# A change to a kernel

A Trainium2 kernel in raw Bass. Each change is traced through the code before it is run; then its result is given, and at the end why.

## The inputs

From the reference program:

~~~python
D_MODEL = 2048
BATCH = 1
SEQ = 256
DEPTH = 1
N_MEM = 256
NORM_EPS = 1e-6
NEG_INF = -1e30
A_HEADS = 12
A_KV_HEADS = 4
A_HEAD_DIM = 64
A_WIDTH = A_HEADS * A_HEAD_DIM
A_KV_WIDTH = A_KV_HEADS * A_HEAD_DIM
WINDOW = 128
BLOCK = 128
ROPE_THETA = 10000.0
R_HEADS = 12
R_HEAD_DIM = 64
R_WIDTH = R_HEADS * R_HEAD_DIM
DECAY_LORA = 64
ICLR_LORA = 64
N_DIR = 2
GN_EPS = 64e-5
R_SHIFT_WIDTH = 3 * R_WIDTH + N_DIR * DECAY_LORA + N_DIR * ICLR_LORA
X_HEADS = 4
X_HEAD_DIM = 128
X_WIDTH = X_HEADS * X_HEAD_DIM
N_BRANCH = 3
IN_WIDTH = (2 * A_WIDTH + 2 * A_KV_WIDTH + R_SHIFT_WIDTH + R_WIDTH
            + 2 * X_WIDTH + N_BRANCH * D_MODEL)
_first_inputs = first_inputs
_narrow_inputs = first_inputs
N_META = 16
POOL_WIDTH = D_MODEL
POOL_WINDOWS = (2, 4, 8, 16)
POOL_GROUPS = len(POOL_WINDOWS)
POOL_GROUP_DIM = POOL_WIDTH // POOL_GROUPS
LRU_WIDTH = D_MODEL
LRU_HEAD_DIM = 256
LRU_HEADS = LRU_WIDTH // LRU_HEAD_DIM
CONV_WIDTH = 4
LRU_C = 8.0
D_FF = 4 * D_MODEL
def setup_inputs(seed=0):
    out = dict(first_inputs(seed))
    for name, value in second_inputs(seed + 1).items():
        if name != "x":
            out[name + "_2"] = value
    for name, value in third_inputs(seed + 2).items():
        if name != "x":
            out[name + "_3"] = value
    return out
def setup_inputs(seed=0):
    import zlib
    import numpy as np
    out = dict(_drawn_inputs(seed))
    spreads = {}
    factors = {'meta_tokens_2': 8.0,
     'norm1_g_2': 8.0,
     'w_in_2': 3.139,
     'pool_w_2': 3.396,
     'pool_scale_2': 8.0,
     'conv_w_2': 64.0,
     'conv_b_2': 64.0,
     'gate_a_w_2': 64.0,
     'gate_a_b_2': 64.0,
     'gate_x_w_2': 64.0,
     'gate_x_b_2': 64.0,
     'lru_lambda_2': 64.0,
     'w_out_2': 3.13,
     'norm2_g_2': 64.0,
     'ln1_b_3': 2.698}
    for name, (base, spread) in spreads.items():
        noise = np.random.default_rng([zlib.crc32(name.encode()), seed]).standard_normal(out[name].shape)
        drawn = base * np.exp(spread * noise) if base else spread * noise
        out[name] = __import__('jax').numpy.asarray(drawn.astype(out[name].dtype))
    for name, factor in factors.items():
        out[name] = (out[name] * factor).astype(out[name].dtype)
    return out
~~~

## The kernel

This version passes the check below. Parts that the changes do not touch are left out, as marked.

~~~python
import numpy as np
import concourse.bass as bass
from concourse import mybir
from contextlib import ExitStack
P = 128
D = 2048
KT = D // P
T = 256
META = 16
TM = META + T
NB = T // P
HALF = KT // 2
# ... lines 13 to 15 left out
A_T = A_HEADS * HD // P
# ... lines 17 to 23 left out
X_T = X_HEADS
# ... lines 25 to 55 left out
ATTN_FIRST = 4
# ... lines 57 to 85 left out
CONSTS = [("ident", 128), ("ones", 128), ("bdones", 128), ("rot", 128), ("istack", 64),
          ("cos", 256), ("sin", 256), ("amask", 512), ("incl_up", 128), ("head_up", 64), ("head_lo", 64),
# ... lines 88 to 94 left out
def constants():
# ... lines 96 to 109 left out
    cos, sin = (np.tile(fn(ang).astype(f), (4, 1)) for fn in (np.cos, np.sin))
# ... lines 111 to 118 left out
    table = {
        "ident": np.eye(P), "ones": np.ones((P, P)), "bdones": same, "rot": rot,
        "istack": (s[:, None] == np.arange(CH)[None, :]), "cos": cos, "sin": sin,
# ... lines 122 to 140 left out
def need(eng, steps, name, it=None):
    eng.wait_ge(steps.sem, steps.at(name, it))
# ... lines 143 to 173 left out
def build(nc, stream, consts, params, w2, a2, wgu, memT, xT, metaT, out):
# ... lines 175 to 178 left out
    with ctx:
# ... lines 180 to 250 left out
        def wide_tile(pe, tile, moving, before=None):
# ... lines 252 to 428 left out
                act.wait_ge(pre_sem, tile.local(1, 1))
                nc.scalar.activation(dst[:, tile.local()], tmp[:, tile.t % 2], func).then_inc(out_sem, 1)
            run_tiles(act, phase, 2, body)
        def act_split_phase(act, phase, hooks=None, peel=1, ahead=None, between=None):
            def body(tile):
                hooked(tile, ahead)
                split_hi(act, tile.later(), (0,))
                hooked(tile, between)
                split_hi(act, tile.later(), (1,))
                hooked(tile, hooks)
            run_tiles(act, phase, 2, body, peel=0 if hooks is None and between is None else peel)
        pad = [at(f"pad{b}", Z + K * 26 + b * 1088, [P, T + 2]) for b in range(2)]
        sh = [at(f"sh{b}", Z + K * 26 + 2176 + b * 1024, [P, T]) for b in range(2)]
        sa = at("sa", Z + 38 * K, [P, 2, T])
        pads_zero, shift_copied, shift_step, agate_pre, agate_out = (
            sem(n) for n in ("pads_zero", "shift_copied", "shift_step", "agate_pre", "agate_out"))
        def beside(k):
            kind, m = ATTN_TILES[k]
            return Tile(FIRST["attn"], k), kind, m, sum(x[0] == kind for x in ATTN_TILES[:k])
        def act_beside(act, tiles):
            for k in tiles:
                tile, kind, m, n = beside(k)
                split_hi(act, tile.later(), (0,))
                if kind == "silu":
                    act.wait_ge(agate_pre, n + 1)
                    nc.scalar.activation(sg[:, m], sa[:, n % 2], ACT.Silu).then_inc(agate_out, 1)
                split_hi(act, tile.later(), (1,))
        def dve_beside(v, tiles, units=(0, 1)):
            for k in tiles:
                tile, kind, m, n = beside(k)
                tile_done(v, tile)
                psum = banks[tile.parity][:, 0:T]
                if kind == "silu":
                    if n >= 2:
                        v.wait_ge(agate_out, n - 1)
                    nc.vector.tensor_tensor(sa[:, n % 2], psum, x_norm.rstd[:], ALU.mult).then_inc(agate_pre, 1)
                    split_lo(v, tile.later())
                    continue
                if n == 0:
                    for b in range(2):
                        nc.vector.memset(pad[b][:], 0.0).then_inc(pads_zero, 1)
                    v.wait_ge(pads_zero, 2)
                p, s = pad[n % 2], sh[n % 2]
                nc.vector.tensor_tensor(p[:, 1:T + 1], psum, x_norm.rstd[:], ALU.mult).then_inc(shift_copied, 1)
                v.wait_ge(shift_copied, n + 1)
                nc.vector.tensor_tensor(s[:], p[:, 0:T], p[:, 2:T + 2], ALU.add).then_inc(shift_step, 1)
                v.wait_ge(shift_step, 3 * n + 1)
                nc.vector.scalar_tensor_tensor(s[:], s[:], 0.5, p[:, 1:T + 1], ALU.mult, ALU.subtract).then_inc(shift_step, 1)
                v.wait_ge(shift_step, 3 * n + 2)
                nc.vector.scalar_tensor_tensor(rkv[:, m], s[:], col("mu", m), p[:, 1:T + 1], ALU.mult, ALU.add).then_inc(shift_step, 1)
                split_lo(v, tile.later(), units)
        def pe_beside(pe, tiles):
            for k in tiles:
                tile = beside(k)[0]
                if k < 2:
                    pe.wait_ge(mem_out, COUNT["mem_kv"] - 1 + k)
                else:
                    _, kind, _, n = beside(k - 2)
                    pe.wait_ge(agate_pre if kind == "silu" else shift_copied, n + 1)
                full_tile(pe, tile, hx)
        def unit_tiles(u):
            first = ATTN_BEFORE + sum(len(x) for x in ATTN_UNITS[:u])
            return list(range(first, first + len(ATTN_UNITS[u])))
        sq_at = at("sq_at", B + 32 * K, [P, 16, T])
        rs_at = sq_at
        rope_tmp = [at(f"rope_tmp{b}", B + (122, 130)[b] * K, [P, 2, T]) for b in range(2)]
        vtok = at("vtok", Z + 32 * K, [P, NB, KV_T * P])
        vmtok = at("vmtok", Z + 34 * K, [P, NB, X_T * P])
        U_ALL = range(A_T + X_T)
        sc = [at(f"sc{b}", Z + 4 * K * b, [P, 4, T]) for b in range(2)]
        pr = [at(f"pr{b}", Z + 8 * K + 4 * K * b, [P, 4, T]) for b in range(2)]
        pt = [at(f"pt{b}", Z + 16 * K + 4 * K * b, [P, 4, T]) for b in range(2)]
        mx = at("mx", Z + 24 * K, [P, 10, 4])
        ngm = at("ngm", Z + 24 * K + 160, [P, 10, 4])
        sm = at("sm", Z + 24 * K + 320, [P, 10, 4])
        es = at("es", Z + 24 * K + 480, [P, 10, 4])
        rd = at("rd", Z + 24 * K + 640, [P, 10, 4])
        at_src = [(pl, k) for k in range(12)] + [(mkv, k) for k in range(4)]
        at_g = ["q_g"] * 6 + ["k_g"] * 2 + ["xq_g"] * 4 + ["xk_g"] * 4
        def exp_names(u):
# ... lines 509 to 523 stand in the diff
                     + ["sc0"] + [n for u in U_ALL for n in (f"sc{u + 1}", f"tr{u}", f"pv{u}") if n != f"sc{len(U_ALL)}"])
        def heads(u):
            return [(HD * h, HD, b) for h in range(2) for b in range(NB)] if u < A_T else [(0, P, b) for b in range(NB)]
        def sc_bank(u, h):
            return banks[2 + h] if u < A_T else banks[2 + u % 2]
        def pt_bank(u, h):
            return banks[4 + h] if u < A_T else banks[4 + u % 2]
        def pv_bank(u):
            return banks[6 + u % 2]
        STAT_BANK = [3, 4, 5, 6, 7, 3, 4, 5]
        VT_BANK, VM_BANK, ROT_BANK = 5, (6, 5), (2, 3, 7, 6)
        def act_squares(act, k):
            if k < 2:
                act.wait_ge(plain_out, (8, 12)[k])
                tiles = pl[:, 0:8] if k == 0 else pl[:, 8:12]
            else:
                act.wait_ge(mem_out, X_T)
                tiles = mkv[:, 0:X_T]
            at_a.done(nc.scalar.activation(sq_at[:, (0, 8, 12)[k]:(8, 12, 16)[k]], tiles, ACT.Square), f"sq{k}")
        def pe_stats(pe, which):
            for b in which:
                need(pe, at_a, "sq0" if b < 4 else "sq1" if b < 6 else "sq2")
                if b >= 5:
                    need(pe, at_a, f"std{b - 5}")
                at_p.done(nc.tensor.matmul(banks[STAT_BANK[b]][:], const("bdones" if b < 4 else "ones"), sq_at[:, 2 * b:2 * b + 2],
                                           start=True, stop=True), f"stat{b}")
        def act_roots(act, which):
            for b in which:
                need(act, at_p, f"stat{b}")
                dim = HD if b < 4 else P
                at_a.done(nc.scalar.activation(rs_at[:, 2 * b:2 * b + 2], banks[STAT_BANK[b]][:].rearrange("p (a t) -> p a t", a=2),
                                               ACT.Sqrt, bias=EPS, scale=1.0 / dim), f"std{b}")
        def dve_factors(v, which):
            for b in which:
                need(v, at_a, f"std{b}")
                at_v.done(nc.vector.reciprocal(rs_at[:, 2 * b:2 * b + 2], rs_at[:, 2 * b:2 * b + 2]), f"rstd{b}")
        def dve_normed(v, first, last, name):
            need(v, at_v, f"rstd{last // 2 - 1}")
            for k, ((buf, c), g) in list(enumerate(zip(at_src, at_g)))[first:last]:
                ins = nc.vector.scalar_tensor_tensor(buf[:, c], buf[:, c], col(g, 0), rs_at[:, k], ALU.mult, ALU.mult)
            at_v.done(ins, name)
# ... lines 565 to 570 stand in the diff
                need(act, at_p, f"vm{b}")
                at_a.done(nc.scalar.activation(vmtok[:, b], banks[VM_BANK[b]][:], ACT.Copy), f"vm{b}")
                act_beside(act, [1 + b])
            act_beside(act, range(3, ATTN_FIRST))
            def exps(u):
                need(act, at_v, f"neg{u}")
                if u >= 2:
                    need(act, at_p, f"tr{u - 2}")
                for n in range(len(heads(u))):
                    src = sc[u % 2][:, n] if u < A_T else sc_bank(u, 0)[:, T * n:T * n + T]
                    last = nc.scalar.activation(pr[u % 2][:, n], src, ACT.Exp, bias=ngm[:, u, n:n + 1],
                                                scale=1.0 if u < A_T else P ** -0.5, accum_out=sm[:, u, n:n + 1])
                at_a.done(last, f"ex{u}")
                if u < A_T:
                    need(act, at_v, f"dsk{u}")
                    at_a.done(nc.scalar.activation(es[:, u], es[:, u], ACT.Exp), f"sk{u}")
            exps(0)
            act_beside(act, range(ATTN_FIRST, ATTN_BEFORE))
            for u in U_ALL:
                first, *others = unit_tiles(u)
                act_beside(act, [first])
                act_kk_root(act, u)
                need(act, at_p, f"tr{u}")
                for h in range(2 if u < A_T else 1):
                    last = nc.scalar.activation(pt[u % 2][:, 2 * h:2 * h + 2],
                                                pt_bank(u, h)[:].rearrange("p (b q) -> p b q", b=NB), ACT.Copy)
                at_a.done(last, f"pt{u}")
                if u + 1 < len(U_ALL):
                    exps(u + 1)
                if u in (A_T - 2, A_T - 1):
                    act_kk_squares(act, u - A_T + 2, u)
                if u == len(U_ALL) - 1:
                    act.wait_ge(warm_zero, 1)
                    nc.scalar.activation(tanh_warm[:], tanh_warm[:], ACT.Tanh).then_inc(warmed, 1)
                act_beside(act, others)
                if u == A_T - 1:
                    act_kk_squares(act, 2, A_T)
                    kk_a.done(nc.scalar.activation(rkv[:, 18], rkv[:, 18], ACT.Tanh), "tanh")
        def pe_rotated(pe):
            need(pe, at_v, "norm")
            for b in range(4):
                at_p.done(nc.tensor.matmul(banks[ROT_BANK[b]][:], const("rot"), pl[:, 2 * b:2 * b + 2], start=True, stop=True), f"rot{b}")
# ... lines 613 to 619 stand in the diff
                    o = (b * KV_T + c) * P
                    last = nc.tensor.transpose(banks[VT_BANK][:, o:o + P], pl[:, 12 + c, b * P:b * P + P], const("ident"))
            at_p.done(last, "vt")
            for b in range(NB):
# ... lines 624 to 629 stand in the diff
            pe_beside(pe, range(2, ATTN_FIRST))
            def scores(u):
                if u == A_T:
                    need(pe, at_v, "xnorm")
                if u >= 2:
                    w = u - 1 if u < A_T or u == A_T else u - 2
                    if w < A_T:
                        need(pe, at_v, f"mask{w}")
                    else:
                        need(pe, at_a, f"ex{w}")
                elif u == 1:
                    need(pe, at_v, "mask0")
                for r, n, b in heads(u):
                    q = pl[r:r + n, u if u < A_T else 8 + u - A_T, b * P:b * P + P]
                    k = pl[r:r + n, A_T + u // 3, :] if u < A_T else mkv[:, u - A_T, :]
                    last = nc.tensor.matmul(sc_bank(u, r // HD)[:, b * T:b * T + T], q, k, start=True, stop=True)
                at_p.done(last, f"sc{u}")
            def values(u):
                first, *others = unit_tiles(u)
                pe_kk(pe, u)
                pe_beside(pe, [first])
                need(pe, at_v, f"pr{u}")
                if u >= 1:
                    need(pe, at_a, f"pt{u - 1}")
                for n, (r, _, b) in enumerate(heads(u)):
                    for kb in range(NB):
                        o = kb * T + b * P
                        last = nc.tensor.transpose(pt_bank(u, r // HD)[:, o:o + P], pr[u % 2][:, n, kb * P:kb * P + P], const("ident"))
                at_p.done(last, f"tr{u}")
                pe_beside(pe, others[:1])
                need(pe, at_a, f"pt{u}")
                if u >= 2:
                    need(pe, at_v, f"y{u - 2}")
                if u in KK_UNITS:
                    need(pe, kk_a, f"root{KK_UNITS.index(u)}")
                for h in range(2 if u < A_T else 1):
                    rows = HD if u < A_T else P
                    for kb in range(NB):
                        c = (2 * (u // 3) + h) * HD if u < A_T else (u - A_T) * P
                        v = (vtok if u < A_T else vmtok)[:, kb, c:c + rows]
                        last = nc.tensor.matmul(pv_bank(u)[h * HD:h * HD + rows, 0:T], v, pt[u % 2][:, 2 * h + kb],
# ... lines 671 to 676 stand in the diff
                if u + 1 < len(U_ALL):
                    scores(u + 1)
                values(u)
        def dve_rope(v, which):
            need(v, at_v, "norm")
            for b in which:
                need(v, at_p, f"rot{b}")
                cos, sin = (const(n).unsqueeze(1).broadcast_to([P, 2, T]) for n in ("cos", "sin"))
                two = pl[:, 2 * b:2 * b + 2]
                t2 = rope_tmp[b % 2][:]
                if b >= 2:
                    need(v, at_v, f"rope{b - 2}")
                at_v.done(nc.vector.tensor_tensor(t2, banks[ROT_BANK[b]][:].rearrange("p (a t) -> p a t", a=2), sin, ALU.mult), f"sin{b}")
                at_v.done(nc.vector.tensor_tensor(two, two, cos, ALU.mult), f"cos{b}")
# ... lines 691 to 702 stand in the diff
                    need(v, at_p, f"sc{u}")
                    if u >= 2:
                        need(v, at_a, f"ex{u - 2}")
                    mask = const("amask").rearrange("p (b k) -> p b k", b=NB)
                    for h in range(2):
                        last = nc.vector.scalar_tensor_tensor(
                            sc[u % 2][:, 2 * h:2 * h + 2], sc_bank(u, h)[:].rearrange("p (b k) -> p b k", b=NB),
                            HD ** -0.5, mask, ALU.mult, ALU.add)
                    at_v.done(last, f"mask{u}")
                    need(v, at_v, f"mask{u}")
                    at_v.done(nc.vector.tensor_reduce(mx[:, u], sc[u % 2][:], AX.X, ALU.max), f"max{u}")
                    need(v, at_v, f"max{u}")
                    sink = par[:, PCOL["sink"] + 4 * u:PCOL["sink"] + 4 * u + 4]
                    at_v.done(nc.vector.tensor_tensor(mx[:, u], mx[:, u], sink, ALU.max), f"msk{u}")
                    need(v, at_v, f"msk{u}")
                    at_v.done(nc.vector.tensor_scalar(ngm[:, u], mx[:, u], -1.0, None, ALU.mult), f"neg{u}")
                    need(v, at_v, f"neg{u}")
                    at_v.done(nc.vector.tensor_tensor(es[:, u], sink, ngm[:, u], ALU.add), f"dsk{u}")
                else:
                    need(v, at_p, f"sc{u}")
                    at_v.done(nc.vector.tensor_reduce(mx[:, u, 0:2], sc_bank(u, 0)[:].rearrange("p (b k) -> p b k", b=NB),
                                                      AX.X, ALU.max), f"max{u}")
                    need(v, at_v, f"max{u}")
                    at_v.done(nc.vector.tensor_scalar(ngm[:, u, 0:2], mx[:, u, 0:2], -(P ** -0.5), None, ALU.mult), f"neg{u}")
            def scale(u):
                nb = len(heads(u))
                if u < A_T:
                    need(v, at_a, f"sk{u}")
                    at_v.done(nc.vector.tensor_tensor(sm[:, u], sm[:, u], es[:, u], ALU.add), f"den{u}")
                    need(v, at_v, f"den{u}")
                else:
                    need(v, at_a, f"ex{u}")
                at_v.done(nc.vector.reciprocal(rd[:, u, 0:nb], sm[:, u, 0:nb]), f"rd{u}")
                need(v, at_v, f"rd{u}")
                for n in range(nb):
                    last = nc.vector.tensor_scalar(pr[u % 2][:, n], pr[u % 2][:, n], rd[:, u, n:n + 1], None, ALU.mult)
                at_v.done(last, f"pr{u}")
            def finish(u):
                first, second, *others = unit_tiles(u)
                final = u == len(U_ALL) - 1
                dve_beside(v, [first])
                if u - 2 in KK_UNITS:
                    dve_kk_normed(v, KK_UNITS.index(u - 2))
# ... lines 746 to 751 stand in the diff
                at_v.done(nc.vector.tensor_tensor(sg[:, m], pv_bank(u)[:, 0:T], sg[:, m], ALU.mult), f"y{u}")
                if final:
                    split_lo(v, beside(second)[0].later(), (1,))
                dve_beside(v, others)
            soft(0)
            dve_beside(v, range(ATTN_FIRST, ATTN_BEFORE))
            kk_v.done(nc.vector.tensor_scalar(hw_sb[:], par[:, PCOL["w0"]:PCOL["w0"] + 24], 0.5, None, ALU.mult), "half")
            nc.vector.memset(tanh_warm[:], 0.0).then_inc(warm_zero, 1)
            for u in U_ALL:
                scale(u)
                if u + 1 < len(U_ALL):
                    soft(u + 1)
                if u - 1 in KK_UNITS:
                    dve_kk_inverse(v, KK_UNITS.index(u - 1))
                finish(u)
        kkn = at("kkn", B + 54 * K, [P, PAIRS, T])
        yall = kkn[:].rearrange("p a (c i) -> p a c i", c=NCH)
        v_tok = [at("v_tok0", B + 130 * K + 32, [P, NCH, CH]), at("v_tok1", 48 * K + 4 * N_CONST, [P, NCH, CH])]
        small = B + 60 * K
        ws = [at(f"ws{d}", small + 256 * d, [P, CH]) for d in range(2)]
        sas = [at(f"sas{d}", small + 512 + 256 * d, [P, CH]) for d in range(2)]
        st = [at(f"st{d}", small + 1024 + 512 * d, [P, 2, CH]) for d in range(2)]
        decay = [at(f"decay{d}", o, [P, NCH, CH + 1]) for d, o in enumerate((49 * K + 4 * N_CONST, B + 129 * K))]
        dirs = []
        for d in range(2):
            o = B + 82 * K + 20 * K * d
            w = {}
            for k, n in enumerate(("abd", "rbd", "bbd", "kbd", "mt", "tm", "brt", "btok", "ktok", "nkatv", "kat", "krt", "u", "x")):
                w[n] = at(f"{n}{d}", o + K * k, [P, NCH, CH])
            w["ml"] = {l: at(f"ml{l}_{d}", o + 13 * K + K * l, [P, NCH, CH]) for l in range(1, LEVELS)}
            for n, k in (("e3", 12), ("th", 13), ("s", 15), ("ad", 17), ("bb", 18), ("kd", 19)):
                w[n] = at(f"{n}_{d}", o + K * k, [P, T])
            w["e1"], w["e2"] = decay[d][:, :, 1 - d:CH + 1 - d], decay[d][:, :, d:CH + d]
            w["end"] = decay[d][:, :, CH * (1 - d):CH * (1 - d) + 1]
            dirs.append(w)
        keep = [at("gate0", B + 122 * K, [P, PAIRS, T]), at("gate1", B + 48 * K, [P, PAIRS, T]), rkv[:, PAIRS:2 * PAIRS]]
        gate_kept = sem("gate_kept")
        nrm_kk = at("nrm_kk", B + 48 * K, [P, PAIRS, T])
        THIRDS = range(3)
        KK_UNITS = [A_T - 1 + b for b in THIRDS]
        kk_a = Steps(sem("kk_act"), ["sq0", "root0", "sq1", "sq2", "tanh", "root1", "root2"])
        kk_v = Steps(sem("kk_dve"), ["half", "max0", "inv0", "max1", "inv1", "kk0", "max2", "inv2", "kk1", "kk2"])
        kk_p = Steps(sem("kk_pe"), [f"stat{b}" for b in THIRDS])
        def third(ap, b):
            return ap[:, 2 * b:2 * b + 2]
        def act_kk_squares(act, b, u):
            need(act, at_p, f"sc{2 * b + 1}")
            act.wait_ge(shift_step, 3 * sum(x[0] == "shift" for x in ATTN_TILES[:unit_tiles(u)[0]]))
            for p in (2 * b, 2 * b + 1):
                last = nc.scalar.activation(nrm_kk[:, p], rkv[:, PAIRS + p], ACT.Square, scale=col("k_k", p))
            kk_a.done(last, f"sq{b}")
        def pe_kk(pe, u):
            if u in KK_UNITS:
                b = KK_UNITS.index(u)
                need(pe, at_v, f"y{u - 2}")
                need(pe, kk_a, f"sq{b}")
                kk_p.done(nc.tensor.matmul(pv_bank(u)[:], const("bdones"), third(nrm_kk, b), start=True, stop=True), f"stat{b}")
        def act_kk_root(act, u):
            if u in KK_UNITS:
                b = KK_UNITS.index(u)
                need(act, kk_p, f"stat{b}")
                kk_a.done(nc.scalar.activation(third(nrm_kk, b), pv_bank(u)[:].rearrange("p (a t) -> p a t", a=2), ACT.Sqrt), f"root{b}")
        def dve_kk_inverse(v, b):
            need(v, kk_a, f"root{b}")
            kk_v.done(nc.vector.tensor_scalar(third(nrm_kk, b), third(nrm_kk, b), 1e-12, None, ALU.max), f"max{b}")
            need(v, kk_v, f"max{b}")
            kk_v.done(nc.vector.reciprocal(third(nrm_kk, b), third(nrm_kk, b)), f"inv{b}")
        def dve_kk_normed(v, b):
            need(v, kk_v, f"inv{b}")
            for p in (2 * b, 2 * b + 1):
                last = nc.vector.scalar_tensor_tensor(kkn[:, p], rkv[:, PAIRS + p], col("k_k", p), nrm_kk[:, p], ALU.mult, ALU.mult)
            kk_v.done(last, f"kk{b}")
        LV = range(1, LEVELS)
        ST = range(NCH)
        D2 = range(2)
        rw_o = Steps(sem("rwkv_pool"), [f"{n}{d}" for d in D2 for n in ("kbd", "rbd")]
                     + [f"{n}{d}" for d in D2 for n in (("t1_", "ml1_", "u0_", "u1_") if d == 0 else ("t1_", "ml1_"))]
                     + [f"ml2_{d}" for d in D2] + ["u1_1"] + [f"ml{l}_{d}" for l in LV if l > 2 for d in D2])
        rw_v = Steps(sem("rwkv_dve"), [f"{n}{d}" for d in D2 for n in ("u", "s")] + [f"{n}{d}" for d in D2 for n in ("ad", "bb", "t", "kd")]
                     + [f"{n}{d}" for d in D2 for n in ("abd", "bbd")]
# ... lines 832 to 1088 left out
        def pe_rwkv(pe):
            pe.wait_ge(agate_pre, A_T + X_T)
            pe.wait_ge(in_lora, 48)
            for p in range(PAIRS):
# ... lines 1093 to 1112 left out
                need(pe, at_v, f"y{A_T + X_T - 2}")
# ... lines 1114 to 1117 left out
                need(pe, at_v, f"y{A_T + X_T - 1}")
# ... lines 1119 to 1228 left out
        yhl = [at(f"yhl{k}", o, [P, n, 2, T], R) for k, (o, n) in enumerate(((B + 74 * K, 8), (B + 54 * K, 6), (48 * K + 4 * CCOL["cos"], 2)))]
# ... lines 1230 to 1269 left out
        def dve_gn_early(v, place):
# ... lines 1271 to 1285 left out
            for q in LO_AT.get(place, ()):
# ... lines 1287 to 1442 left out
        def branches(pe, tile, bank, before=None):
# ... lines 1444 to 2120 left out
        def act_gla(act):
# ... lines 2122 to 2181 left out
            for t in range(last):
                split_hi(act, gla_tile(t).later())
                for step in after.get(t, ()):
# ... lines 2185 to 2188 left out
        def dve_gla(v):
# ... lines 2190 to 2269 left out
            for t in range(last + 1):
# ... lines 2271 to 2278 left out
                for step in after.get(t, ()):
                    step()
        def pe_gla(pe):
# ... lines 2282 to 2351 left out
            for t in range(COUNT["gla"]):
# ... lines 2353 to 2357 left out
                for step in after.get(t, ()):
# ... lines 2359 to 2638 left out
        def _(act):
# ... lines 2640 to 2671 left out
            act_plain(act, {0: after_plain0, **{t: with_mem(t, own.get(t, lambda: None)) for t in range(4, 13)}})
# ... lines 2673 to 2700 left out
        def _(v):
# ... lines 2702 to 2714 left out
            late[11] = lambda: (split_mem(14), dve_factors(v, [0]))
            late[12], late[13] = lambda: dve_factors(v, [1]), lambda: dve_factors(v, [2])
            dve_plain(v, late)
            dve_scaled_phase(v, "mem_kv", mem_norm, mkv, mem_out, {0: lambda: mem_norm.dve_rstd(v)}, {0: lambda: dve_factors(v, [3]), 1: lambda: dve_factors(v, [4]), 2: lambda: dve_factors(v, [5]),
                              3: lambda: dve_normed(v, 0, 8, "norm"), 6: lambda: dve_rope(v, (0, 1)), 7: lambda: dve_rope(v, (2, 3)),
# ... lines 2720 to 2820 left out
def params_of(a):
# ... lines 2822 to 2829 left out
    for name, n in PARAMS:
# ... lines 2831 to 2833 left out
        else:
            c = a[named.get(name, name)].reshape(-1)
# ... lines 2836 to 2860 left out
~~~

## The check

Each version is built for the chip and then run in the instruction-level simulator with its race detector on. The run must end, and the outputs must be finite and agree with the reference within bounds. A version can fail by a data race, a semaphore race, a deadlock, NaN or inf, wrong values, a read of memory that it has not written, or a refusal by the build. The simulator fills memory that was never written with NaN and refuses most reads of bytes that still belong to an earlier tile.

## Change 1, to the kernel above

~~~diff
--- before.py
+++ after.py
@@ -509,15 +509,16 @@
             return [f"ex{u}"] * (u < len(U_ALL)) + [f"sk{u}"] * (u < A_T)
         at_a = Steps(sem("attn_act"), ["sq0"] + [f"std{b}" for b in range(4)] + ["sq1", "std4", "std5", "sq2", "std6", "std7", "vt", "vm0", "vm1"]
                      + exp_names(0) + [n for u in U_ALL for n in [f"pt{u}"] + exp_names(u + 1)])
+        CROSS_NORM = {1: ["rstd6"], 2: ["rstd7"], 3: ["xnorm"]}
         def attn_dve_names():
             names = [f"rstd{b}" for b in range(6)] + ["norm"]
-            names += [f"{s}{b}" for b in range(4) for s in ("sin", "cos", "rope")] + ["rstd6", "rstd7", "xnorm"]
+            names += [f"{s}{b}" for b in range(4) for s in ("sin", "cos", "rope")]
             def soft(u):
                 return [f"{s}{u}" for s in (("mask", "max", "msk", "neg", "dsk") if u < A_T else ("max", "neg"))]
             names += soft(0)
             for u in U_ALL:
                 names += ([f"den{u}"] if u < A_T else []) + [f"rd{u}", f"pr{u}"]
-                names += (soft(u + 1) if u + 1 < len(U_ALL) else []) + [f"y{u}"]
+                names += (soft(u + 1) if u + 1 < len(U_ALL) else []) + CROSS_NORM.get(u, []) + [f"y{u}"]
             return names
         at_v = Steps(sem("attn_dve"), attn_dve_names())
         at_p = Steps(sem("attn_pe"), [f"stat{b}" for b in range(8)] + [f"rot{b}" for b in range(4)] + ["vt", "vm0", "vm1"]
@@ -565,6 +566,7 @@
         def act_attn(act):
             act.wait_ge(mem_out, COUNT["mem_kv"])
             act_beside(act, [0])
+            need(act, at_v, "rope2")
             need(act, at_p, "vt")
             at_a.done(nc.scalar.activation(vtok[:], banks[VT_BANK][:].rearrange("p (b c) -> p b c", b=NB), ACT.Copy), "vt")
             for b in range(NB):
@@ -613,7 +615,6 @@
         def pe_attn(pe):
             pe_beside(pe, [0])
             need(pe, at_a, "std7")
-            need(pe, at_v, "rope3")
             pe.wait_ge(mem_out, COUNT["mem_kv"])
             for b in range(NB):
                 for c in range(KV_T):
@@ -624,6 +625,8 @@
                 if b == 1:
                     pe_beside(pe, [1])
                     need(pe, at_a, "vt")
+                else:
+                    need(pe, at_v, "sin3")
                 for c in range(X_T):
                     last = nc.tensor.transpose(banks[VM_BANK[b]][:, c * P:c * P + P], mkv[:, 4 + c, b * P:b * P + P], const("ident"))
                 at_p.done(last, f"vm{b}")
@@ -671,6 +674,7 @@
                                                 start=kb == 0, stop=kb == NB - 1)
                 at_p.done(last, f"pv{u}")
                 pe_beside(pe, others[1:])
+            need(pe, at_v, "rope3")
             scores(0)
             pe_beside(pe, range(ATTN_FIRST, ATTN_BEFORE))
             for u in U_ALL:
@@ -691,12 +695,7 @@
                 need(v, at_v, f"cos{b}")
                 at_v.done(nc.vector.tensor_tensor(two, two, t2, ALU.add), f"rope{b}")
         def dve_attn(v):
-            dve_beside(v, [0])
-            dve_factors(v, [6])
-            dve_beside(v, [1])
-            dve_factors(v, [7])
-            dve_beside(v, range(2, ATTN_FIRST))
-            dve_normed(v, 8, 16, "xnorm")
+            dve_beside(v, range(ATTN_FIRST))
             def soft(u):
                 nb = len(heads(u))
                 if u < A_T:
@@ -746,6 +745,10 @@
                 if final:
                     split_lo(v, beside(second)[0].later(), (0,))
                 dve_beside(v, [second], () if final else (0, 1))
+                if u in (1, 2):
+                    dve_factors(v, [5 + u])
+                if u == 3:
+                    dve_normed(v, 8, 16, "xnorm")
                 need(v, at_p, f"pv{u}")
                 v.wait_ge(agate_out, u + 1)
                 m = u if u < A_T else 12 + u - A_T
~~~

### Trace

1. The diff, hunk by hunk.
- Names: "rstd6", "rstd7" and "xnorm" leave the place before soft(0) and enter units 1, 2 and 3, just before y{u}, on semaphore attn_dve.
- act_attn: adds a wait for "rope2" before the copy into vtok (bank 5 to Z+32K).
- pe_attn: drops the "rope3" wait that stood before the vt transposes.
- pe_attn: for b == 0, adds a wait for "sin3" before the vm0 transposes (bank 6).
- pe_attn: adds "rope3" before scores(0).
- dve_attn: factors 6 and 7 and the xnorm pass leave the start; tiles 0 to 3 run together.
- finish(u): factors 6 at u=1, factors 7 at u=2, xnorm at u=3, touching rs_at, pl[8:12] and mkv[0:4].

2. Do the names match the issue order? For u=1 the code issues den1, rd1, pr1, then mask2, max2, msk2, neg2, dsk2, then rstd6 in finish(1), then y1. The list gives the same order, CROSS_NORM standing between soft(2) and y1. Unit 2 gives soft(3), rstd7, y2; unit 3 gives soft(4), xnorm, y3. Unit 0 and the last unit, 9, have no entry in the dictionary and no added call. Start: rope3 is followed by mask0 in both. The total is unchanged, and every increment comes from VectorE. The numbering holds.

3. Are the late operands ready? dve_factors(6) waits for std6, and dve_factors(7) for std7. PE already waits for std7 before vt, and ScalarE makes both before its "vt" step in the list. dve_normed(8,16) waits for "rstd7", whose count lies above rstd4, rstd5 and rstd6. So rs_at[:,8:16] is inverted and landed. The Trainium skill's VectorE page warns that same-engine read-after-write is not safe without a semaphore; this explicit wait supplies it.

4. Who reads the late-normed data? Indices 8..11 are pl[8..11], and 12..15 are mkv[0..3]. Units 0 to 5 read pl[0..5] as q and pl[6], pl[7] as k. The vm transposes read mkv[4+c], that is 4 to 7; vt reads pl[12], pl[13]. None overlaps. First reader: scores(6) with pl[8] and mkv[0], behind need(pe, at_v, "xnorm"). Later cross units follow on the same PE queue.

5. Can that wait close a cycle? PE issues scores(6) just before values(5), after values(4). VectorE issues xnorm in finish(3) before it waits for pv3. pv3 comes from values(3), and scores(4) comes before that. Nothing needed by xnorm lies after scores(6). At u=1, rstd6 needs only the early std6. No cycle.

6. Does anything overwrite rs_at while it lives longer? It takes 16*256*4 = 16 KiB, B+32K to B+48K. The unit-time buffers whose bases are printed start at its end or beyond: nrm_kk at B+48K, kkn at B+54K. The attention scratch is based on Z. The definitions of B, Z and `sg`, and any DMA into the stretch, are left out, so a writer in units 0 to 3 is not excluded.

7. PE without rope3 before vt. The transposes write bank 5. Its previous use is stat7, read by std7, which PE still waits for. rot0..3 use banks 2, 3, 7, 6, never 5. Is pl[12], pl[13] still ordered as input? PE waits for mem_out at COUNT["mem_kv"]. Those increments belong to the VectorE scaled phase issued after dve_plain, and VectorE is strict FIFO. "norm", already awaited in pe_rotated, is likewise later than the plain phase. The input is covered without rope3.

8. vm0 writes bank 6, which also held rot3. The VectorE reader of rot3 is the instruction marked "sin3"; the later cos3 and rope3 touch only SBUF. The new wait therefore closes the same-bank access. The earlier stat3 reader, std3, is below std7. vm1 goes to bank 5 and waits for at_a "vt", ScalarE's read of that bank. That wait stands as before.

9. Scores and values banks. scores(0) writes banks 2 and 3, holding rot0 and rot1; rope3 now stands directly ahead, above sin0 and sin1. tr0 uses banks 4 and 5: pr0 requires ex0, which lies after ScalarE's vm1 read of bank 5. pv0 uses bank 6 after pt0, hence after the vm0 copy; pv1 uses bank 7, after sin2. Scores also read pl[0..7] after the rotation, complete at rope3.

10. SBUF alias on vtok. vtok is 2 KiB at Z+32K and vmtok 4 KiB at Z+34K, while rope_tmp0 is at B+122K and rope_tmp1 at B+130K. Could ScalarE overwrite a rope temporary that VectorE still reads? Formerly vt implied rope3; now ScalarE waits for rope2, the last use of rope_tmp0 (b=2). If Z = B+90K, vtok is exactly rope_tmp0, vmtok ends at B+128K, sa ends at B+130K, and rope_tmp1 begins there. rope2 then suffices. A Z of B+98K would put vtok on rope_tmp1, but Z's line is left out. ScalarE also runs act_beside([0]) before this; if tile 0 is silu, it waits for agate_pre 1, incremented by VectorE after all ropes, and that would order rope3 anyway.

11. Start of attention for stalls. PE: tile 0, vt, sin3, vm0, tile 1, at_a vt, vm1, tiles 2 and 3. ScalarE: tile 0, rope2, vt copy, vm0 copy, tile 1, vm1 copy, tile 2, tile 3. VectorE: tiles 0 to 3. PE tiles 2 and 3 wait for VectorE tiles 0 and 1; VectorE's agate_out waits refer to tiles two silu steps back, which ScalarE reaches after vm copies that PE can feed. The ropes precede dve_attn on VectorE, so rope2 and sin3 never depend on this part.

12. Weighing. Step numbering, semaphore ownership, bank reuse and late normalization all close. The riskiest new access is ScalarE's earlier write of vtok beside rope 3; need(act, at_v, "rope2") closes it if vtok shares bytes only with rope_tmp0, the base being unprinted. The riskiest bank access, vm0 into bank 6, is closed by need(pe, at_v, "sin3"). No printed line leads to a failure, so the forecast is a pass.

Verdict before the run: it passes the check (chance of passing: 86 in 100).

### Result

The version passed the check. It also gave the right result on a Trainium2 chip.

## Why change 1 passed

A near version failed with a data race:

~~~text
RaceCondition: Single-core race (core 0)
WRITE(vtok_87) without proper synchronization with prior op READ(rope_tmp0_85) which is DVE instruction #152, but this WRITE is only synchronized with DVE instructions through #147.
Prior Instruction I-4781 : DVE TensorTensor wait:S[attn_dve]>=15 out=[dt.float32@pl_63_set+1024:[[3584, 128], [1, 512]]] in=[dt.float32@pl_63_set+1024:[[3584, 128], [1, 512]], dt.float32@rope_tmp0_85_set:[[512, 128], [1, 512]]] op=AluOpType.add  update:S[attn_dve]++1
[cut]
~~~

From that version to this one:

~~~diff
--- before.py
+++ after.py
@@ -567,4 +567,5 @@
             act.wait_ge(mem_out, COUNT["mem_kv"])
             act_beside(act, [0])
+            need(act, at_v, "rope2")
             need(act, at_p, "vt")
             at_a.done(nc.scalar.activation(vtok[:], banks[VT_BANK][:].rearrange("p (b c) -> p b c", b=NB), ACT.Copy), "vt")
~~~

The tightest place is ScalarE's copy into `vtok`, whose bytes overlap `rope_tmp0`, last read by the add of `rope2`. Before the change, PE passed `need(pe, at_v, "rope3")` before the transposes that signal "vt", so ScalarE's `need(act, at_p, "vt")` covered every rope add. The change removes that PE wait from the path. `need(act, at_v, "rope2")` restores the ordering directly.

The near version lacks only that line. Its message names WRITE(`vtok_87`) against READ(`rope_tmp0_85`). The reading instruction adds into `pl` at element 1024, which is tile 4 of 256 elements, so b = 2. Its wait `attn_dve>=15` is "cos2" (six rstd, "norm", then eight rope steps), and its own completion makes 16, "rope2".

Waiting for rope 3 is not needed here. Each rope temporary and `vtok` take 2 KiB, so the overlap puts `vtok`'s start below B+124K. `vmtok` then ends below B+130K, where `rope_tmp1` begins.

The rule comes from code and message: an overlapping write on another engine needs a semaphore path from the last reader. On PSUM, "sin3" guards bank 6, and its count already lies above "sin0" and "sin1", the readers of banks 2 and 3; "rope3" before `scores(0)` covers the rotated `pl[6]` that it reads. No version without those waits is shown.

The trace in hindsight. The forecast was right. Step 10 decided it: `need(act, at_v, "rope2")` protects `rope_tmp0` from the earlier `vtok` write. Step 10 rested on the left-out base of Z and tried two values. The near version's message confirms the overlap with `rope_tmp0`, which excludes the tried Z of B+98K, though it does not fix Z exactly. It also shows that tile 0 did not order ScalarE after rope 2, so the silu case raised there did not supply the protection. Step 6 rested on left-out bases and writers too; the pass showed no conflict there in the simulator.

To carry over. When a wait is removed or moved later on one engine, list the engines that inherited ordering through that engine's signals, and check each of their writes to aliased bytes against the last reader of the old buffer.
